# A change to a kernel

A Trainium2 kernel in raw Bass. Each change is traced through the code before it is run; then its result is given, and at the end why.

## The inputs

From the reference program:

~~~python
D_MODEL = 1024
BATCH = 1
SEQ = 1024
DEPTH = 1
CHUNK = 64
N_MIXERS = 2
D_FF = 2816
N_Q_HEADS = 16
N_KV_HEADS = 4
HEAD_DIM = 64
GQA_GROUP = N_Q_HEADS // N_KV_HEADS
Q_DIM = N_Q_HEADS * HEAD_DIM
KV_DIM = N_KV_HEADS * HEAD_DIM
QKV_DIM = Q_DIM + 2 * KV_DIM
WINDOW = 128
WINDOW_CHUNKS = WINDOW // CHUNK
N_PREV_CHUNKS = WINDOW_CHUNKS - 1
KEY_SPAN = WINDOW_CHUNKS * CHUNK
EXPAND = 2
D_INNER = EXPAND * D_MODEL
SSM_HEAD_DIM = 64
SSM_HEADS = D_INNER // SSM_HEAD_DIM
SSM_GROUPS = 8
HEADS_PER_GROUP = SSM_HEADS // SSM_GROUPS
D_STATE = 128
CONV_WIDTH = 4
CONV_DIM = D_INNER + 2 * SSM_GROUPS * D_STATE
IN_PROJ_DIM = D_INNER + CONV_DIM + SSM_HEADS
DT_MIN = 0.001
DT_MAX = 0.1
NORM_EPS = 1e-6
kernel_name = "hybrid_swa_sink_mamba2_macaron"
_drawn_inputs = setup_inputs
def setup_inputs(seed: int = 0) -> dict:
    key = jax.random.key(seed)
    ks = iter(jax.random.split(key, 40))
    n_attn = (DEPTH + N_MIXERS - 1) // N_MIXERS
    n_ssm = (DEPTH + N_MIXERS - 2) // N_MIXERS
    f32 = jnp.float32
    def nrm(shape, fan_in):
        return jax.random.normal(next(ks), shape, f32) * fan_in ** -0.5
    def gain(shape):
        return 1.0 + 0.02 * jax.random.normal(next(ks), shape, f32)
    def small(shape, s=0.01):
        return s * jax.random.normal(next(ks), shape, f32)
    x = jax.random.normal(next(ks), (BATCH, SEQ, D_MODEL), f32)
    u = jax.random.uniform(next(ks), (n_ssm, SSM_HEADS), f32)
    dt0 = jnp.exp(u * (math.log(DT_MAX) - math.log(DT_MIN)) + math.log(DT_MIN))
    dt_bias = dt0 + jnp.log(-jnp.expm1(-dt0))
    a_log = jnp.log(jax.random.uniform(next(ks), (n_ssm, SSM_HEADS), f32, 1.0, 16.0))
    return {
        "x": x,
        "ffn1_norm": gain((DEPTH, D_MODEL)),
        "ffn1_w_gate": nrm((DEPTH, D_MODEL, D_FF), D_MODEL),
        "ffn1_w_up": nrm((DEPTH, D_MODEL, D_FF), D_MODEL),
        "ffn1_w_down": nrm((DEPTH, D_FF, D_MODEL), D_FF),
        "mix_norm": gain((DEPTH, D_MODEL)),
        "ffn2_norm": gain((DEPTH, D_MODEL)),
        "ffn2_w_gate": nrm((DEPTH, D_MODEL, D_FF), D_MODEL),
        "ffn2_w_up": nrm((DEPTH, D_MODEL, D_FF), D_MODEL),
        "ffn2_w_down": nrm((DEPTH, D_FF, D_MODEL), D_FF),
        "attn_w_qkv": nrm((n_attn, D_MODEL, QKV_DIM), D_MODEL),
        "attn_b_qkv": small((n_attn, QKV_DIM)),
        "attn_sinks": small((n_attn, N_Q_HEADS), 0.5),
        "attn_w_o": nrm((n_attn, Q_DIM, D_MODEL), Q_DIM),
        "attn_b_o": small((n_attn, D_MODEL)),
        "ssm_w_in": nrm((n_ssm, D_MODEL, IN_PROJ_DIM), D_MODEL),
        "ssm_conv_w": nrm((n_ssm, CONV_WIDTH, CONV_DIM), CONV_WIDTH),
        "ssm_conv_b": small((n_ssm, CONV_DIM)),
        "ssm_dt_bias": dt_bias,
        "ssm_a_log": a_log,
        "ssm_d": gain((n_ssm, SSM_HEADS)),
        "ssm_norm": gain((n_ssm, D_INNER)),
        "ssm_w_out": nrm((n_ssm, D_INNER, D_MODEL), D_INNER),
        "final_norm": gain((D_MODEL,)),
    }
def setup_inputs(seed=0):
    import zlib
    import numpy as np
    out = dict(_drawn_inputs(seed))
    spreads = {}
    factors = {'ffn1_norm': 6.908,
     'mix_norm': 8.0,
     'ffn2_norm': 21.663,
     'attn_b_qkv': 5.3,
     'attn_sinks': 8.0,
     'attn_b_o': 46.32,
     'final_norm': 8.441}
    for name, (base, spread) in spreads.items():
        noise = np.random.default_rng([zlib.crc32(name.encode()), seed]).standard_normal(out[name].shape)
        drawn = base * np.exp(spread * noise) if base else spread * noise
        out[name] = __import__('jax').numpy.asarray(drawn.astype(out[name].dtype))
    for name, factor in factors.items():
        out[name] = (out[name] * factor).astype(out[name].dtype)
    return out
~~~

## The kernel

This version passes the check below. Parts that the changes do not touch are left out, as marked.

~~~python
from contextlib import ExitStack
import concourse.bass as bass
from concourse import mybir
P = 128
T, D, F = 1024, 1024, 2816
TT, KD = T // P, D // P
HALF = 512
GROUP = 2 * P
GROUPS = F // GROUP
HEADS, KV_HEADS, DH, CHUNK = 16, 4, 64, 64
KV_DIM = KV_HEADS * DH
EPS = 1e-6
RING = 4
TURN_LAG = 3
KB = 1024
F32, F32R = mybir.dt.float32, mybir.dt.float32r
ALU, ACT, AX = mybir.AluOpType, mybir.ActivationFunctionType, mybir.AxisListType
A11, A12, S2, S3, S1, A22, S4, A21 = range(8)
PRODUCTS = 7
HI_BEFORE = [0, 2, 6, 4, 8, 10, 12]
LO_BEFORE = [0, 2, 8, 4, 6, 10, 12]
SUM_BEFORE = {S3: 0, S2: 2, S1: 4, A22: 6}
# ... lines 23 to 28 stand in the diff
OWN = GROUPS - SPLITS
FINAL_ORDER = [0, 1, 4, 2, 5, 3, 6]
TURN_AFTER = [70, 71, 73, 75]
DOWN_SUM_AT = [9, 10, 11, 12, 13, 14, 15, 16, 18, 19, 20]
DOWN_TO = [(0, 0), (0, 0), (1, 0), (1, 1), (1, 1), (1, 0), (0, 1)]
QKV_UNITS = 4 + 10
O_UNITS = 16
R_QKV = 0
R_O = R_QKV + 2 * QKV_UNITS
S_QKV = 0
S_O = S_QKV + 24
N_FFN1, N_MIX, N_FFN2, N_FINAL = 0, TT, 2 * TT, 3 * TT
N_FFN = [N_FFN1, N_FFN2]
QKV_TILES = [("v", 0, 0), ("v", 1, 0)] + [t for i in range(2)
                                          for t in [("k", i, 0)] + [("q", i, e) for e in range(4)]]
QKV_SLOT = [1, 3, 5]
Q_SLOT = {(0, 0): 4, (0, 1): 0, (1, 0): 2, (1, 1): 4}
SPLIT_AHEAD = [[16], [17], [18], [19, 20], [21], [22], [23], []]
FORMS = 32
TURNED = 16
SUM_FORMS = [S2, S3, S1, S4]
FORMS_FOR = {A11: 8, A12: 8, S2: 20, S3: 24, S1: 28, A22: 16, S4: 32}
def o_group(group):
    return group // 4, group % 4 // 2, group % 2
def o_slots(group):
    if group % 2 == 0:
        return 1, 3
    return (0, 5) if group < 4 else (4, 5)
def split_place(q, n):
    if not q or n < LAST_PRODUCT:
        return n % SPLITS, n - SPLITS if n >= SPLITS else None
    if n < LAST_PRODUCT + OWN:
        return SPLITS + n - LAST_PRODUCT, None
    return (n - OWN) % SPLITS, n - GROUPS
def split_loads(q, n):
    r = split_place(q, n)[0]
    if r >= SPLITS:
# ... lines 66 to 72 left out
    before = [n for n in range(r) if ring_bank(n) == ring_bank(r)]
# ... lines 74 to 91 left out
def slots_before(q, g0):
    return 14 * (GROUPS * q + g0) - 6 * (q + 1)
# ... lines 94 to 101 left out
def trunk(nc, x, ffn1_norm, ffn1_w_gate, ffn1_w_up, ffn1_w_down, mix_norm, ffn2_norm,
# ... lines 103 to 107 left out
    x_res = at("x_res", 0, [P, TT, D])
# ... lines 109 to 123 left out
    stage = [at("stage_g", 144, [P, KD, GROUP]), at("stage_u", 152, [P, KD, GROUP])]
# ... lines 125 to 162 left out
    with ctx:
# ... lines 164 to 167 left out
        banks = [bank(f"bank{n}") for n in range(8)]
# ... lines 169 to 172 left out
        gate_up_loaded = sem("gate_up_loaded")
# ... lines 174 to 183 left out
        slot_hi = sem("slot_hi")
        slot_sum = sem("slot_sum")
        slot_ready = sem("slot_ready")
        gate_up_done = sem("gate_up_done")
# ... lines 188 to 207 left out
        form_kept = sem("form_kept")
# ... lines 209 to 240 left out
        def h_of(q, m):
            j = m - N_FFN[q]
            return x_res[:, tile_of(m), :] if j < 4 else hn[:, j - 4, :]
        def kept(q, form, j):
            return x_res[:, tile_of(N_FFN[q] + j), form * HALF:(form + 1) * HALF]
# ... lines 246 to 259 left out
        def _(sp):
# ... lines 261 to 266 left out
            def load_stage(q, column):
                for m, weights in enumerate((gates[q], ups[q])):
                    sp.dma_start(stage[m][:, :, :],
                                 weights[:, bass.ds(column, GROUP)].rearrange("(k p) c -> p k c", p=P)
                                 ).then_inc(gate_up_loaded, 16)
            def load_x(source, t):
                sp.dma_start(x_res[:, t, :], source[t * P:(t + 1) * P, :]).then_inc(x_loaded[t], 16)
            def spill_x(t):
                sp.wait_ge(ring_free, RING + R_O + O_UNITS * (t // 4 + 1) - (3 - t % 4))
                sp.dma_start(x_mid[t * P:(t + 1) * P, :], x_res[:, t, :]).then_inc(spilled[t], 16)
            def load_down_w(q, r, c):
                two, dh = [(0, 0), (1, 0), (0, 1), (1, 1)][r]
                g = slice(4 * c, min(4 * c + 4, GROUPS))
                rows = downs[q].rearrange("(g two p) n -> two p g n", two=2, p=P)
                sp.dma_start(down_w[r][:, g, :], rows[two][:, g, dh * HALF:(dh + 1) * HALF]
                             ).then_inc(down_w_loaded[r][c], 16)
            def store_hidden(q, i, g0, form):
                b = BUF_OF[form]
                sp.dma_start(hidden_forms[q][bass.ds(i * P + (form * GROUPS + g0) * P, P), :], buf[b][:, :]
                             ).then_inc(buf_stored[b], 16)
            def stores(q, i, g0, part):
                n = 4 * (GROUPS * q + g0)
                if part == 0:
                    sp.wait_ge(hidden_done, nth(i, 4, n + 1))
                    store_hidden(q, i, g0, A11)
                elif part == 1:
                    sp.wait_ge(hidden_done, nth(i, 4, n + 2))
                    store_hidden(q, i, g0, A22)
                else:
                    sp.wait_ge(hidden_summed, nth(i, 4, n + 1))
                    store_hidden(q, i, g0, S1)
                    sp.wait_ge(hidden_summed, nth(i, 4, n + 2))
                    store_hidden(q, i, g0, S3)
                    sp.wait_ge(hidden_summed, nth(i, 4, n + 3))
                    store_hidden(q, i, g0, S2)
                    sp.wait_ge(hidden_done, nth(i, 4, n + 4))
                    store_hidden(q, i, g0, A12)
                    sp.wait_ge(hidden_summed, nth(i, 4, n + 4))
# ... lines 305 to 310 stand in the diff
                                 ).then_inc(buf_stored[BUF_OF[form]], 16)
                for n, (form, b) in enumerate(((A11, 0), (A12, 1), (None, 2), (A22, 3))):
                    if form is not None:
                        sp.wait_ge(hidden_done, 4 * GROUPS * q + n + 1)
                        store(form, hidden_first[q][b][:, :])
                for n, form in enumerate((S1, S3, S2, S4)):
                    sp.wait_ge(hidden_summed, 4 * GROUPS * q + n + 1)
                    store(form, buf[BUF_OF[form]][:, :])
            def group(q, i, g0, first=False):
                if first:
                    sp.wait_ge(slot_sum, 8 * others_before(q, 2))
                    sp.wait_ge(slot_ready, slots_before(q, 1) + FIRST_BEFORE[S4] + 2)
                else:
                    sp.wait_ge(slot_ready, nth(i, 14, slots_before(q, g0 + 1)))
                load_stage(q, i * GROUP + (g0 + 1) * GROUP)
                for part in range(3):
                    stores(q, i, g0, part)
            def load_a(q, n):
                p, g = divmod(n, GROUPS)
                r = split_place(q, n)[0]
                sp.dma_start(a_raw[r][:, :], hidden_forms[q][(p * GROUPS + g) * P:(p * GROUPS + g + 1) * P, :]
                             ).then_inc(a_loaded[r], 16)
            def feed_forward(q, source):
                first_group(q)
                group(q, 0, 1, first=True)
                with sp.Fori(0, GROUPS - 3) as i:
                    group(q, i, 2)
                before = steps_before(q, GROUPS - 1)
                sp.wait_ge(gate_up_done, before + 4)
                for c in range(3):
                    load_down_w(q, B11, c)
                stores(q, 0, GROUPS - 1, 0)
                sp.wait_ge(gate_up_done, before + 8)
                sp.wait_ge(buf_stored[BUF_OF[A11]], 16 * (GROUPS * q + SPLITS))
                for n in range(SPLITS):
                    load_a(q, n)
                stores(q, 0, GROUPS - 1, 1)
                sp.wait_ge(gate_up_done, before + 12)
# ... lines 349 to 351 left out
                sp.wait_ge(gate_up_done, before + 14)
                for n in range(SPLITS, STEPS):
# ... lines 354 to 365 left out
                    if n in (7, 9, 11, 13, 24, 26, 28, 30):
                        half, j = divmod([7, 9, 11, 13, 24, 26, 28, 30].index(n), 4)
# ... lines 368 to 442 left out
        def _(pool):
# ... lines 444 to 449 left out
            for t in range(TT):
                pool.wait_ge(hn_done, N_MIX + t + 1)
                pool.tensor_tensor(x_res[:, t, :], x_res[:, t, :], b_o_row[:, :], ALU.add).then_inc(b_o_added, 1)
# ... lines 453 to 457 left out
                    pool.wait_ge(probs_zeroed, b + 1 if b < 8 else b - 5)
                pool.tensor_tensor(probs[:, b % 4], probs[:, b % 4],
                                   soft_inv[:, b % 4, :].rearrange("p (j o) -> p j o", o=1).broadcast_to([P, 4, P]),
                                   ALU.mult).then_inc(probs_ready, 1)
        @block.tensor
        def _(pe):
            def three_passes(psum, parts, first, last):
                mm = None
                for n, ((w_hi, w_lo), (m_hi, m_lo)) in enumerate(parts):
                    for v, (lhs, rhs) in enumerate(((w_hi, m_hi), (w_hi, m_lo), (w_lo, m_hi))):
                        mm = pe.matmul(psum, lhs, rhs, start=(first and n == 0 and v == 0),
                                       stop=(last and n == len(parts) - 1 and v == 2),
                                       skip_group_check=True)
                return mm
            def columns(slot_, half, ks):
                return [((w_k[:, slot_, 0, k, :], w_k[:, slot_, 1, k, :]),
                         (hT[:, half, 0, k, :], hT[:, half, 1, k, :]))
                        for k in ks]
            def turn_block(q, v):
                form, j = form_of(v)
                m = N_FFN[q] + (4 + j if form in (A21, A22) else j)
                before = turned_before(q, v)
                if before is not None and before < 8:
                    pe.wait_ge(form_kept, 8 * q + before + 1)
                elif before is not None:
                    pe.wait_ge(form_ready, FORMS * q + before + 1)
                    pe.wait_ge(form_summed, form_summed_at(q, S2, (before - 8) // 2))
                elif q and v == 0:
                    pe.wait_ge(o_ready, 16)
                elif q and v == 8:
                    pe.wait_ge(ring_free, RING + R_O + 2 * O_UNITS)
                if v == 0 and not q:
                    pe.wait_ge(ident_ready, 2)
                pe.wait_ge(hn_done, m + 1)
                half = 0 if form in (A11, A21) else HALF
                for k in range(4):
# ... lines 494 to 502 stand in the diff
                if p in (4, 6):
                    pe.wait_ge(hidden_done, 4 * GROUPS * q + (1 if p == 4 else 2))
                three_passes(banks[m if p in (0, 1, 4, 5) else 2 + m][:, :],
                             [((slot[q][b][m][:, 0, kt, :], slot[q][b][m][:, 1, kt, :]),
                               (forms[:, FORM_AT[form], 0, kt, :], forms[:, FORM_AT[form], 1, kt, :]))
                              for kt in range(4)], p % 2 == 0, p % 2 == 1).then_inc(gate_up_done, 1)
            def gate_up_step(q, i, g0, k, m, first=False):
                others = others_before(q, g0)
                x_bank, y_bank = m, 2 + m
                if first:
                    pe.wait_ge(slot_ready, slots_before(q, 1) + FIRST_BEFORE[k] + m + 1)
                    pe.wait_ge(form_ready, FORMS * q + FORMS_FOR[k])
                else:
                    pe.wait_ge(slot_ready, nth(i, 14, slots_before(q, g0) + LO_BEFORE[k] + m + 1))
                if k in (0, 1) and first:
                    pe.wait_ge(hidden_done, 4 * GROUPS * q + (3 if k == 0 else 4))
                elif k == 0:
                    pe.wait_ge(hidden_done if m else silu_done, nth(i, 4, 4 * (GROUPS * q + g0)))
                elif k == 1:
                    pe.wait_ge(block_summed, nth(i, 6, 6 * others - 1 + m))
                elif k in (2, 4, 6):
                    pe.wait_ge(part_copied, nth(i, 6, 6 * others + k - 1 + m))
                elif k in (3, 5):
                    pe.wait_ge(block_summed, nth(i, 6, 6 * others + k - 2 + m))
                three_passes(banks[y_bank if k in (1, 3, 5) else x_bank][:, :],
                             [((slot[q][k][m][:, 0, kt, :], slot[q][k][m][:, 1, kt, :]),
                               (forms[:, k, 0, kt, :], forms[:, k, 1, kt, :])) for kt in range(4)],
                             k in (0, 1, 3), k in (1, 5, 6)).then_inc(gate_up_done, 1)
            def group(q, i, g0):
                for k in range(PRODUCTS):
                    for m in range(2):
                        gate_up_step(q, i, g0, k, m)
            def blocks(q, first, last):
# ... lines 536 to 543 stand in the diff
                plain_step(q, 2, 0)
                blocks(q, 10, 12)
                plain_step(q, 2, 1)
                blocks(q, 12, 14)
                plain_step(q, 3, 0)
                blocks(q, 14, 16)
                plain_step(q, 3, 1)
                for p in range(4, 8):
                    for m in range(2):
                        plain_step(q, p, m)
                for k in range(PRODUCTS):
                    for m in range(2):
                        gate_up_step(q, 0, 1, k, m, True)
            def down_tile(q, n, j):
                p, g = divmod(n, GROUPS)
                r = split_place(q, n)[0]
                rows = slice(j * P, (j + 1) * P)
                if g == 0 and p >= 2:
                    pe.wait_ge(down_free, 28 * q + 4 * (p - 2) + j + 1)
                mm = three_passes(banks[4 * (1 - p % 2) + j][:, :],
                                  [((a_ring[r][:, 0, rows], a_ring[r][:, 1, rows]),
                                    (b_ring[r][:, 0, :], b_ring[r][:, 1, :]))],
                                  g == 0 and p in (0, 1, 3), g == GROUPS - 1 and p in (1, 5, 6))
                if g == GROUPS - 1:
                    mm.then_inc(down_full, 1)
                elif j == 3 and (n < LAST_PRODUCT or not q):
                    mm.then_inc(down_step, 1)
            def down(q, between):
                for n in range(STEPS if between else LAST_PRODUCT):
                    if n == GROUPS:
                        pe.wait_ge(silu_done, 4 * GROUPS * (q + 1))
                        pe.wait_ge(hidden_done, 4 * GROUPS * (q + 1))
                        pe.wait_ge(block_summed, 6 * (GROUPS - 1) * (q + 1))
                    pe.wait_ge(down_ready, 2 * STEPS * q + 2 * (n + 1))
                    for j in range(4):
                        down_tile(q, n, j)
                    if between and n in TURN_AFTER:
                        between(TURN_AFTER.index(n))
# ... lines 582 to 592 left out
            def turn(t):
# ... lines 594 to 598 left out
                for k in range(KD):
                    mm = pe.transpose(banks[2 * (t % 2) + k // 4][:, (k % 4) * P:(k % 4 + 1) * P],
                                      hn[:, t % 4, k * P:(k + 1) * P], ident[:, :])
                mm.then_inc(turned, 1)
            def keep_clock(count):
                for _ in range(count):
                    pe.matmul(banks[0][:, 0:P], ident[:, :], ident[:, :], start=True, stop=True)
# ... lines 606 to 612 left out
            def v_unit(half, j):
# ... lines 614 to 619 left out
                three_passes(banks[ring_bank(r)][:, 0:KV_DIM],
# ... lines 621 to 623 left out
            def qk_unit(half, j, part=None):
# ... lines 625 to 629 left out
                mm = three_passes(banks[ring_bank(r)][:, :], columns(QKV_SLOT[j % 3], half, ks),
                                  part != 1, part != 0)
                if part != 0:
                    mm.then_inc(ring_full, 1)
            def o_unit(half, n):
# ... lines 635 to 642 left out
                three_passes(banks[ring_bank(r)][:, :],
# ... lines 644 to 647 left out
            def scores(u):
# ... lines 649 to 652 left out
                for cc in range(2):
                    c = 2 * (4 * half + j) + cc
                    for pair in range(2):
                        col = (2 * cc + pair) * P
                        for s in range(2):
                            rows = slice(64 * s, 64 * s + 64)
                            lhs = q_T[half, i][rows, 2 * j + cc, 2 * pair:2 * pair + 2, :].rearrange("p e q -> p (e q)")
                            if c == 0:
                                for n in range(2):
                                    mm = pe.matmul(banks[score_bank(u, s)][:, col + 64 * n:col + 64 * n + 64], lhs,
                                                   k_T[rows, i, 0:64], start=True, stop=True)
                            else:
                                mm = pe.matmul(banks[score_bank(u, s)][:, col:col + P], lhs,
                                               k_T[rows, i, 64 * (c - 1):64 * (c + 1)], start=True, stop=True)
                            if cc == 1 and pair == 1:
                                mm.then_inc(scores_done, 1)
            def turn_probs(u):
                for s in range(2):
# ... lines 671 to 680 left out
                    for block_ in range(4):
                        mm = pe.transpose(banks[2 + s][:, block_ * P:(block_ + 1) * P], probs[:, b % 4, block_, :], ident[:, :])
                    mm.then_inc(probs_turned, 1)
            def times_v(u):
# ... lines 685 to 690 left out
                for cc in range(2):
                    cols = slice(cc * 256, (cc + 1) * 256)
                    for s in range(2):
                        mm = pe.matmul(banks[output_bank(u)][DH * s:DH * (s + 1), cols],
                                       v_at[:, 2 * t + cc, i * P + DH * s:i * P + DH * (s + 1)],
                                       probs_T[:, u % 2, s, cols], start=True, stop=True)
                mm.then_inc(pv_done, 1)
# ... lines 698 to 747 left out
        def _(act):
            def hi_of(stage_, slot_view):
                act.activation(slot_view, stage_, ACT.Copy).then_inc(proj_hi, 1)
            def square_to(m, dst):
# ... lines 752 to 755 left out
                act.activation(dst, x_res[:, tile_of(m), :], ACT.Square,
# ... lines 757 to 764 left out
            def form_hi_of(q, v):
                form, j = form_of(v)
                if v < 8:
                    act.wait_ge(form_kept, 8 * q + v + 1)
                    src = kept(q, form, j)
                elif v < TURNED:
                    act.wait_ge(form_turned, TURNED * q + v + 1)
                    src = banks[turn_bank(q, v)][:, :]
# ... lines 773 to 779 left out
                if v == 28:
                    act.wait_ge(gate_up_done, steps_before(q, 1) - 2)
                act.activation(forms[:, FORM_AT[form], 0, :, j * P:(j + 1) * P],
                               src.rearrange("p (k c) -> p k c", k=4), ACT.Copy).then_inc(form_hi, 1)
            def keep(q, v):
                act.wait_ge(form_turned, TURNED * q + v + 1)
                act.activation(kept(q, *form_of(v)), banks[turn_bank(q, v)][:, :], ACT.Copy).then_inc(form_kept, 1)
# ... lines 787 to 790 left out
            def plain_hi(q, b):
                for m in range(2):
                    act.wait_ge(gate_up_loaded, 32 * (GROUPS * q + 1))
                    if q and b < 2:
                        act.wait_ge(pv_done, 16)
                    elif q and b == 2:
                        act.wait_ge(proj_ready, S_O + 16)
                    elif b == 3:
                        act.wait_ge(hn_done, N_FFN[q] + 6)
                        if q:
                            act.wait_ge(spilled[4], 16)
                            act.wait_ge(spilled[5], 16)
                    src = stage[m][:, 4 * (b % 2):4 * (b % 2) + 4, P * (b // 2):P * (b // 2) + P]
                    act.activation(slot[q][b][m][:, 0, :, :], src, ACT.Copy).then_inc(slot_hi, 1)
            def plain_silu(q, c):
                act.wait_ge(gate_up_done, steps_before(q, 1) - 16 + 4 * c + 3)
# ... lines 807 to 809 left out
                act.activation(hidden_first[q][c][:, :], banks[2 * (c % 2)][:, :], ACT.Silu).then_inc(silu_done, 1)
            def slot_hi_of(q, i, g0, k, first=False):
                for m in range(2):
                    if k in (0, 1, 6):
                        act.wait_ge(gate_up_loaded, nth(i, 32, 32 * (GROUPS * q + g0 + 1)))
                        if not first:
                            act.wait_ge(gate_up_done, nth(i, 14, steps_before(q, g0 - 1) + 2 * k + m + 1))
                        elif k == 6:
                            act.wait_ge(form_ready, FORMS * (q + 1))
                        else:
                            act.wait_ge(gate_up_done, steps_before(q, 1) - 16 + 2 * (4 + k) + m + 1)
                        src = stage[m][:, 0 if k == 0 else 4:4 if k == 0 else 8, P if k == 6 else 0:GROUP if k == 6 else P]
# ... lines 822 to 825 left out
                    act.activation(slot[q][k][m][:, 0, :, :], src, ACT.Copy).then_inc(slot_hi, 1)
            def copy_part(q, i, g0, c):
                n = GROUPS * q + g0
                k, m = divmod(c, 2)
                act.wait_ge(gate_up_done, nth(i, 14, steps_before(q, g0) + 4 * k + m + 1))
# ... lines 831 to 833 left out
                act.activation(buf[c][:, :], banks[m][:, :], ACT.Copy).then_inc(part_copied, 1)
# ... lines 835 to 838 left out
            def silu_last(q, i, g0):
                n = GROUPS * q + g0
                act.wait_ge(gate_up_done, nth(i, 14, steps_before(q, g0) + 13))
                act.wait_ge(buf_stored[6], nth(i, 16, 16 * n))
                act.activation(buf[6][:, :], banks[0][:, :], ACT.Silu).then_inc(silu_done, 1)
# ... lines 844 to 865 left out
                copy_part(q, i, g0, 2)
                copy_part(q, i, g0, 3)
                if not last:
                    slot_hi_of(q, i, g0 + 1, 0)
                    slot_hi_of(q, i, g0 + 1, 1)
                copy_part(q, i, g0, 4)
                copy_part(q, i, g0, 5)
                silu_block(q, i, g0, 1)
                if not last:
                    slot_hi_of(q, i, g0 + 1, 3)
                    slot_hi_of(q, i, g0 + 1, 2)
                else:
                    down_hi_of(q, 0)
                    down_hi_of(q, 1)
                silu_block(q, i, g0, 2)
                if not last:
                    slot_hi_of(q, i, g0 + 1, 4)
                else:
                    down_hi_of(q, 2)
                    down_hi_of(q, 3)
                silu_last(q, i, g0)
                if not last:
                    slot_hi_of(q, i, g0 + 1, 5)
                    slot_hi_of(q, i, g0 + 1, 6)
                else:
                    down_hi_of(q, 4)
                    down_hi_of(q, 5)
            def first_groups(q):
                m = N_FFN[q] + 4
                def square(j):
                    if q:
                        act.wait_ge(ring_free, RING + R_O + 2 * O_UNITS - (3 - j))
                        if j == 0:
                            act.wait_ge(pv_done, 16)
                    else:
                        act.wait_ge(x_loaded[tile_of(m + j)], 16)
                    square_to(m + j, hn[:, j, :])
# ... lines 903 to 910 stand in the diff
                root(m)
                square(1)
                root(m + 1)
                plain_hi(q, 2)
                square(2)
# ... lines 916 to 921 stand in the diff
                plain_silu(q, 0)
                his(12, 16)
                plain_silu(q, 1)
                his(16, 24)
                slot_hi_of(q, 0, 1, 0, True)
                plain_silu(q, 2)
                slot_hi_of(q, 0, 1, 1, True)
                his(24, 32)
                plain_silu(q, 3)
                slot_hi_of(q, 0, 1, 2, True)
                slot_hi_of(q, 0, 1, 3, True)
                slot_hi_of(q, 0, 1, 6, True)
                slot_hi_of(q, 0, 1, 5, True)
                act.wait_ge(form_ready, FORMS * q + FORMS_FOR[S1])
                group(q, 0, 1, first=True)
            def feed_forward(q):
                first_groups(q)
                with act.Fori(0, GROUPS - 3) as i:
                    group(q, i, 2)
                group(q, 0, GROUPS - 1, last=True)
            act.wait_ge(started, 1)
            act.activation(stat[:, ROOT, 0:1], stat[:, RSTD, 0:1], ACT.Sqrt)
            for j in range(4):
                act.wait_ge(x_loaded[tile_of(j)], 16)
                square_to(j, junk[:, :])
                root(j)
            keep_and_split(0, 0, 3)
            feed_forward(0)
            loads = [0, 0]
            def hi_qkv(n):
                loads[n % 2] += 32 if QKV_TILES[n % 12][0] == "q" else 16
                act.wait_ge(qkv_loaded[n % 2], loads[n % 2])
                if n >= 3:
                    act.wait_ge(ring_full, qkv_done(n - 3))
                hi_of(stage_qkv[:, n % 2], w_k[:, QKV_SLOT[n % 3], 0])
            def norm_back(t):
# ... lines 958 to 960 left out
                for h in range(2):
                    act.activation(hT[:, t // 4, 0, 4 * h:4 * h + 4, (t % 4) * P:(t % 4 + 1) * P],
                                   banks[2 * (t % 2) + h][:, :].rearrange("p (k c) -> p k c", k=4), ACT.Copy
# ... lines 964 to 1007 left out
            def exps(u):
                half, i, j = u // 8, u % 8 // 4, u % 4
                for s in range(2):
# ... lines 1011 to 1017 left out
                    for n in range(4):
                        lo = 64 if n in first else 0
                        act.activation(probs[:, b % 4, n, lo:], banks[score_bank(u, s)][:, n * P + lo:(n + 1) * P], ACT.Exp,
# ... lines 1021 to 1024 left out
            def take_probs(u):
                for s in range(2):
# ... lines 1027 to 1030 left out
                    act.activation(probs_T[:, u % 2, s, :], banks[2 + s][:, :], ACT.Copy).then_inc(probs_T_ready, 1)
            def take_outputs(u):
                half, i, j = u // 8, u % 8 // 4, u % 4
                act.wait_ge(pv_done, u + 1)
                act.activation(
                    hT[:, half, 0, 4 * i:4 * i + 4, j * P:(j + 1) * P].rearrange("p e (c q) -> p e c q", c=2),
                    banks[output_bank(u)][:, :].rearrange("p (c e q) -> p e c q", c=2, e=4), ACT.Copy).then_inc(o_hi_done, 1)
# ... lines 1038 to 1097 left out
            def square_half(j, dh):
# ... lines 1099 to 1106 left out
                act.activation(junk_mix[:, dh * HALF:(dh + 1) * HALF], x_res[:, j, dh * HALF:(dh + 1) * HALF], ACT.Square,
# ... lines 1108 to 1131 left out
        def _(dve):
# ... lines 1133 to 1160 left out
            def normed(m, dst):
                dve.wait_ge(norm_w_loaded, 16 * (m // TT + 1))
                dve.wait_ge(rstd_done, m + 1)
                dve.scalar_tensor_tensor(out=dst, in0=x_res[:, tile_of(m), :], scalar=stat[:, RSTD, m % 4:m % 4 + 1],
# ... lines 1165 to 1172 left out
                dve.tensor_scalar(first_half[:, 1, :], first_half[:, 0, :], 1.0 / D, EPS, ALU.mult, ALU.add
                                  ).then_inc(half_summed, 1)
            def weigh_last():
                dve.wait_ge(norm_w_loaded, 16 * (N_FINAL // TT + 1))
                dve.wait_ge(stored[3], 16)
                dve.tensor_tensor(hn[:, 3, 0:HALF], x_res[:, 3, 0:HALF], norm_w[:, 0:HALF], ALU.mult
                                  ).then_inc(last_weighted, 1)
            def finish():
                m = N_FINAL + TT - 1
                dve.wait_ge(rstd_done, m + 1)
                dve.scalar_tensor_tensor(out=hn[:, 3, HALF:D], in0=x_res[:, 3, HALF:D], scalar=stat[:, RSTD, 3:4],
                                         in1=norm_w[:, HALF:D], op0=ALU.mult, op1=ALU.mult).then_inc(last_finished, 1)
            def form_lo_of(q, v):
                form, j = form_of(v)
                dve.wait_ge(form_hi, FORMS * q + v + 1)
                if v < 8:
                    src = kept(q, form, j)
                else:
                    src = banks[turn_bank(q, v)][:, :] if v < TURNED else form_raw(q, form, j)
                rows = slice(j * P, (j + 1) * P)
                dve.tensor_tensor(forms[:, FORM_AT[form], 1, :, rows], src.rearrange("p (k c) -> p k c", k=4),
                                  forms[:, FORM_AT[form], 0, :, rows].bitcast(F32), ALU.subtract).then_inc(form_ready, 1)
            def form_sums(q, j):
                a21, a22 = banks[turn_bank(q, 8 + 2 * j)][:, :], banks[turn_bank(q, 9 + 2 * j)][:, :]
                dve.wait_ge(form_kept, 8 * q + j + 1)
                dve.wait_ge(form_turned, TURNED * q + 8 + 2 * j + 2)
                dve.tensor_tensor(form_raw(q, S3, j), kept(q, A11, j), a21, ALU.subtract).then_inc(form_summed, 1)
                dve.wait_ge(form_summed, form_summed_at(q, S3, j))
                if q and j == 0:
                    dve.wait_ge(pv_done, 16)
                dve.tensor_tensor(form_raw(q, S2, j), a22, form_raw(q, S3, j), ALU.subtract).then_inc(form_summed, 1)
            def form_last_sums(q, j):
                dve.wait_ge(form_summed, form_summed_at(q, S2, j))
                dve.tensor_tensor(form_raw(q, S1, j), kept(q, A11, j), form_raw(q, S2, j), ALU.add
                                  ).then_inc(form_summed, 1)
                dve.wait_ge(form_kept, 8 * q + 4 + j + 1)
                dve.tensor_tensor(form_raw(q, S4, j), kept(q, A12, j), form_raw(q, S2, j), ALU.subtract
# ... lines 1210 to 1216 stand in the diff
            def plain_hidden(q, c):
                dve.wait_ge(silu_done, 4 * GROUPS * q + c + 1)
                dve.wait_ge(gate_up_done, steps_before(q, 1) - 16 + 4 * c + 4)
                h = hidden_first[q][c][:, :]
                dve.tensor_tensor(h, h, banks[2 * (c % 2) + 1][:, :], ALU.mult).then_inc(hidden_done, 1)
            def plain_sums(q, part):
                n = 4 * GROUPS * q
                h11, h12, h21, h22 = hidden_first[q]
                if part == 0:
                    dve.wait_ge(hidden_done, n + 4)
                    dve.wait_ge(form_ready, FORMS * q + FORMS_FOR[S1])
                    dve.tensor_tensor(buf[0][:, :], h21[:, :], h22[:, :], ALU.add).then_inc(hidden_summed, 1)
                    dve.tensor_tensor(buf[4][:, :], h11[:, :], h21[:, :], ALU.subtract).then_inc(hidden_summed, 1)
                else:
                    dve.wait_ge(hidden_summed, n + 1)
                    dve.tensor_tensor(buf[2][:, :], buf[0][:, :], h11[:, :], ALU.subtract).then_inc(hidden_summed, 1)
                    dve.wait_ge(hidden_summed, n + 3)
                    dve.tensor_tensor(buf[3][:, :], h12[:, :], buf[2][:, :], ALU.subtract).then_inc(hidden_summed, 1)
            def slot_sums(q, i, g0, k, first=False):
                n = GROUPS * q + g0
                sums = 8 * others_before(q, g0)
                for m in range(2):
                    b11, b12 = stage[m][:, 0:4, 0:P], stage[m][:, 0:4, P:GROUP]
                    b21, b22 = stage[m][:, 4:8, 0:P], stage[m][:, 4:8, P:GROUP]
                    dve.wait_ge(gate_up_loaded, nth(i, 32, 32 * (n + 1)))
                    if not first:
                        dve.wait_ge(gate_up_done, nth(i, 14, steps_before(q, g0 - 1) + 2 * k + m + 1))
                    elif k in (2, 3):
                        dve.wait_ge(gate_up_done, steps_before(q, 1) - 16 + 2 * (4 + k) + m + 1)
                    elif k == 5:
                        dve.wait_ge(form_ready, FORMS * (q + 1))
                    else:
                        dve.wait_ge(hidden_summed, 4 * n)
                        for form in (A11, A12, A22):
                            dve.wait_ge(buf_stored[BUF_OF[form]], 16 * n)
                    if k == 3:
# ... lines 1253 to 1262 left out
            def slot_lo_of(q, i, g0, k, first=False):
                for m in range(2):
                    dve.wait_ge(slot_hi, nth(i, 14, slots_before(q, g0) + (FIRST_BEFORE if first else HI_BEFORE)[k] + m + 1))
                    if k in (0, 1, 6):
                        src = stage[m][:, 0 if k == 0 else 4:4 if k == 0 else 8, P if k == 6 else 0:GROUP if k == 6 else P]
                    else:
                        src = raw[q][k][m][:, :, :]
                    dve.tensor_tensor(slot[q][k][m][:, 1, :, :], src, slot[q][k][m][:, 0, :, :].bitcast(F32),
                                      ALU.subtract).then_inc(slot_ready, 1)
            def sum_block(q, i, g0, c, m):
                b = [0, 4, 2][c] + m
                dve.wait_ge(part_copied, nth(i, 6, 6 * others_before(q, g0) + b + 1))
                dve.wait_ge(gate_up_done, nth(i, 14, steps_before(q, g0) + [3, 7, 11][c] + m))
                dve.tensor_tensor(buf[b][:, :], buf[b][:, :], banks[2 + m][:, :], ALU.add).then_inc(block_summed, 1)
            def hidden(q, i, g0, c):
# ... lines 1278 to 1283 left out
                else:
                    dve.wait_ge(gate_up_done, nth(i, 14, steps_before(q, g0) + 14))
                    dve.tensor_tensor(buf[6][:, :], buf[6][:, :], banks[1][:, :], ALU.mult).then_inc(hidden_done, 1)
# ... lines 1287 to 1327 left out
            def add_down(q, p, j):
# ... lines 1329 to 1335 left out
                cols = x_res[:, t, dh * HALF:(dh + 1) * HALF]
                dve.scalar_tensor_tensor(out=cols, in0=banks[4 * (1 - p % 2) + j][:, :], scalar=0.5, in1=cols,
# ... lines 1338 to 1352 left out
                hidden(q, i, g0, 1)
                if first:
                    slot_sums(q, i, g0 + 1, 3)
                    slot_sums(q, i, g0 + 1, 2)
                if not last:
                    slot_sums(q, i, g0 + 1, 4)
                else:
                    down_lo_of(q, 0)
                    down_lo_of(q, 1)
                sum_block(q, i, g0, 2, 0)
                if not last:
                    slot_lo_of(q, i, g0 + 1, 3)
                sum_block(q, i, g0, 2, 1)
                hidden(q, i, g0, 2)
                if not last:
                    slot_sums(q, i, g0 + 1, 5)
                hidden_sums(q, i, g0)
                if not last:
                    slot_lo_of(q, i, g0 + 1, 4)
                else:
                    down_lo_of(q, 2)
                    down_lo_of(q, 3)
                hidden(q, i, g0, 3)
                hidden_last_sum(q, i, g0)
                if not last:
                    slot_lo_of(q, i, g0 + 1, 2)
                    slot_lo_of(q, i, g0 + 1, 5)
                    slot_lo_of(q, i, g0 + 1, 6)
                else:
                    down_lo_of(q, 4)
                    down_lo_of(q, 5)
            def first_groups(q, before):
                m = N_FFN[q] + 4
                def los(first, last):
                    for v in range(first, last):
                        form_lo_of(q, v)
# ... lines 1389 to 1396 stand in the diff
                before(1)
                scale(0)
                plain_lo(q, 2)
                before(2)
                scale(1)
                before(3)
                scale(2)
# ... lines 1404 to 1409 stand in the diff
                plain_hidden(q, 0)
                los(12, 16)
                form_sums(q, 2)
                form_sums(q, 3)
                plain_hidden(q, 1)
                los(16, 24)
                slot_lo_of(q, 0, 1, 0, True)
                plain_hidden(q, 2)
                slot_lo_of(q, 0, 1, 1, True)
                for j in range(4):
                    form_last_sums(q, j)
                los(24, 32)
                plain_hidden(q, 3)
                slot_sums(q, 0, 1, 3, True)
                slot_sums(q, 0, 1, 2, True)
                plain_sums(q, 0)
                slot_sums(q, 0, 1, 5, True)
                slot_lo_of(q, 0, 1, 2, True)
                plain_sums(q, 1)
                slot_lo_of(q, 0, 1, 3, True)
                slot_lo_of(q, 0, 1, 6, True)
                slot_lo_of(q, 0, 1, 5, True)
                slot_sums(q, 0, 1, 4, True)
                group(q, 0, 1, first=True)
            def feed_forward(q, before):
                first_groups(q, before)
                with dve.Fori(0, GROUPS - 3) as i:
                    group(q, i, 2)
                group(q, 0, GROUPS - 1, last=True)
                for n in range(SPLITS, 72):
                    if n % GROUPS == SPLITS and n > SPLITS:
                        for j in range(4):
                            add_down(q, n // GROUPS - 1, j)
                    if n in DOWN_SUM_AT:
                        down_sum(q, "T3", DOWN_SUM_AT.index(n))
                    down_lo_of(q, n)
                    if n in DOWN_SUM_AT:
                        down_sum(q, "T2", DOWN_SUM_AT.index(n))
# ... lines 1448 to 1474 left out
            def norm_back(t):
                for h in range(2):
                    dve.wait_ge(hT_hi_done, 2 * t + h + 1)
                    rows = slice((t % 4) * P, (t % 4 + 1) * P)
                    ins = dve.tensor_tensor(hT[:, t // 4, 1, 4 * h:4 * h + 4, rows],
                                            banks[2 * (t % 2) + h][:, :].rearrange("p (k c) -> p k c", k=4),
                                            hT[:, t // 4, 0, 4 * h:4 * h + 4, rows].bitcast(F32), ALU.subtract)
                ins.then_inc(hT_ready, 1)
            def take_v(half, j):
                r = R_QKV + half * QKV_UNITS + j
                dve.wait_ge(ring_full, r + 1)
                dve.tensor_tensor(v_at[:, 2 * (4 * half + j) + 1, :], banks[ring_bank(r)][:, 0:KV_DIM],
                                  v_bias[:, :], ALU.add).then_inc(ring_free, 1)
            def take_qk(half, j):
# ... lines 1489 to 1491 left out
                src = banks[ring_bank(r)][:, :]
# ... lines 1493 to 1537 left out
            def maxima(u):
                half, i, j = u // 8, u % 8 // 4, u % 4
                for s in range(2):
# ... lines 1541 to 1546 left out
                    step(dve.tensor_reduce(soft[:, TOP, b % 4, :], banks[score_bank(u, s)][:, :].rearrange("p (j k) -> p j k", j=4),
# ... lines 1548 to 1559 left out
            def take_output(u):
# ... lines 1561 to 1564 left out
                dve.tensor_tensor(heads(1), banks[output_bank(u)][:, :].rearrange("p (c e q) -> p e c q", c=2, e=4),
# ... lines 1566 to 1569 left out
            def add_o(half, n):
# ... lines 1571 to 1573 left out
                cols = x_res[:, 4 * half + n % 4, dh * HALF:(dh + 1) * HALF]
                dve.scalar_tensor_tensor(out=cols, in0=banks[ring_bank(r)][:, :], scalar=1.0, in1=cols,
# ... lines 1576 to 1678 left out
~~~

## The check

Each version is built for the chip and then run in the instruction-level simulator with its race detector on. The run must end, and the outputs must be finite and agree with the reference within bounds. A version can fail by a data race, a semaphore race, a deadlock, NaN or inf, wrong values, a read of memory that it has not written, or a refusal by the build. The simulator fills memory that was never written with NaN and refuses most reads of bytes that still belong to an earlier tile.

## Change 1, to the kernel above

~~~diff
--- before.py
+++ after.py
@@ -23,6 +23,7 @@
 FIRST_BEFORE = [0, 2, 4, 6, 12, 10, 8]
 FIRST_SUM = {S3: 0, S2: 2, A22: 4, S1: 6}
 PLAIN = [(A11, 0), (A12, 1), (A11, 2), (A12, 3), (A21, 0), (A22, 1), (A21, 2), (A22, 3)]
+PLAIN_SPLIT = [[1, 2, 3, 0], [0, 1, 2, 3]]
 STEPS = PRODUCTS * GROUPS
 SPLITS = 6
 LAST_PRODUCT = (PRODUCTS - 1) * GROUPS
@@ -305,6 +306,8 @@
                     store_hidden(q, i, g0, S4)
             def first_group(q):
                 sp.wait_ge(slot_ready, slots_before(q, 1))
+                if not q:
+                    sp.wait_ge(gate_up_done, 2)
                 load_stage(q, GROUP)
                 def store(form, src):
                     sp.dma_start(hidden_forms[q][form * GROUPS * P:(form * GROUPS + 1) * P, :], src
@@ -494,9 +497,16 @@
                     mm = pe.transpose(banks[turn_bank(q, v)][:, k * P:(k + 1) * P],
                                       h_of(q, m)[:, half + k * P:half + (k + 1) * P], ident[:, :])
                 mm.then_inc(form_turned, 1)
+            def first_step(m):
+                pe.wait_ge(gate_up_loaded, 32)
+                pe.wait_ge(form_kept, 4)
+                for kt in range(4):
+                    mm = pe.matmul(banks[m][:, :], stage[m][:, kt, 0:P], x_res[:, 4:8, kt * P:(kt + 1) * P],
+                                   start=kt == 0, stop=False, skip_group_check=True)
+                mm.then_inc(gate_up_done, 1)
             def plain_step(q, p, m):
                 form, b = PLAIN[p]
-                pe.wait_ge(slot_ready, slots_before(q, 1) - 8 + 2 * b + m + 1)
+                pe.wait_ge(slot_ready, slots_before(q, 1) - 8 + 2 * PLAIN_SPLIT[q].index(b) + m + 1)
                 pe.wait_ge(form_ready, FORMS * q + [4, 8, 8, 8, 16, 16, 16, 16][p])
                 if p == 0 and q:
                     pe.wait_ge(exp_done, 32)
@@ -536,8 +546,11 @@
                 for v in range(first, last):
                     turn_block(q, v)
             def first_groups(q):
-                plain_step(q, 0, 0)
-                plain_step(q, 0, 1)
+                for m in range(2):
+                    if q:
+                        plain_step(q, 0, m)
+                    else:
+                        first_step(m)
                 plain_step(q, 1, 0)
                 plain_step(q, 1, 1)
                 blocks(q, 8, 10)
@@ -903,8 +916,9 @@
                 def his(first, last):
                     for v in range(first, last):
                         form_hi_of(q, v)
-                plain_hi(q, 0)
-                if not q:
+                if q:
+                    plain_hi(q, 0)
+                else:
                     keep_and_split(q, 3, 8)
                 plain_hi(q, 1)
                 square(0)
@@ -916,6 +930,8 @@
                 root(m + 2)
                 his(8, 10)
                 plain_hi(q, 3)
+                if not q:
+                    plain_hi(q, 0)
                 square(3)
                 root(m + 3)
                 his(10, 12)
@@ -1210,7 +1226,7 @@
                                   ).then_inc(form_summed, 1)
             def plain_lo(q, b):
                 for m in range(2):
-                    dve.wait_ge(slot_hi, slots_before(q, 1) - 8 + 2 * b + m + 1)
+                    dve.wait_ge(slot_hi, slots_before(q, 1) - 8 + 2 * PLAIN_SPLIT[q].index(b) + m + 1)
                     src = stage[m][:, 4 * (b % 2):4 * (b % 2) + 4, P * (b // 2):P * (b // 2) + P]
                     dve.tensor_tensor(slot[q][b][m][:, 1, :, :], src, slot[q][b][m][:, 0, :, :].bitcast(F32),
                                       ALU.subtract).then_inc(slot_ready, 1)
@@ -1389,8 +1405,9 @@
                 def scale(j):
                     rstd(m + j)
                     normed_form(q, 4 + j)
-                plain_lo(q, 0)
-                if not q:
+                if q:
+                    plain_lo(q, 0)
+                else:
                     los(3, 8)
                 plain_lo(q, 1)
                 before(0)
@@ -1404,6 +1421,8 @@
                 los(8, 10)
                 form_sums(q, 0)
                 plain_lo(q, 3)
+                if not q:
+                    plain_lo(q, 0)
                 los(10, 12)
                 form_sums(q, 1)
                 scale(3)
~~~

### Trace

1. Hunks in order.
   - `PLAIN_SPLIT` is added.
   - `first_group` on SP gains `gate_up_done >= 2` for q=0.
   - PE gains `first_step(m)`, which reads `stage[m]` and `x_res`, writes banks 0 and 1, and waits on `gate_up_loaded` and `form_kept`.
   - `plain_step` takes its `slot_ready` position from `PLAIN_SPLIT`.
   - PE `first_groups` uses `first_step` for q=0 in place of product 0.
   - ACT drops `plain_hi(0, 0)` from the front and places it after `plain_hi(q, 3)`.
   - `plain_lo` waits on `slot_hi` by `PLAIN_SPLIT`.
   - DVE moves `plain_lo(0, 0)` likewise.

2. Does the split order match the counts? For q=0, ACT issues b = 1, 2, 3, 0, and so does DVE. `PLAIN_SPLIT[0] = [1,2,3,0]` gives indices 0, 1, 2, 3. `slots_before(0,1)` is 14 - 6 = 8, so the waits are 1,2 for b=1; 3,4 for b=2; 5,6 for b=3; 7,8 for b=0. For q=1 the list is the identity, so those numbers are unchanged. `slot_hi` has ACT as its producer here and `slot_ready` has DVE, each in queue order, so the counts name the right slots.

3. Who reads `slot[0][0]`? `PLAIN` has (A11,0) at p=0 and (A21,0) at p=4. For q=0 only p=4 remains, and it waits for 7 and 8. The second group's `slot_hi_of(..., 0, True)` waits for `gate_up_done` at 16 - 16 + 8 + m + 1 = 9 + m, which is step p=4, m. The later overwrite of that slot therefore follows its only reader on PE.

4. Does `first_step` compute the same product? Old p=0 used `stage[m][:, 0:4, 0:P]`, split through slot 0, with form A11. The new `lhs` is `stage[m][:, kt, 0:P]`, the same columns. `form_hi_of` reads `kept(q, A11, j)` as "p (k c)" into `forms[..., k, j*P:(j+1)*P]`. Block kt of form A11 is thus, for j = 0..3, `x_res[:, tile_of(j), kt*P:(kt+1)*P]`. The new `rhs` equals it if `tile_of(j) = 4 + j` for q=0.

5. Is `tile_of` swapped there? Its body is left out. `finish` pairs m = N_FINAL + 7 with `x_res[:, 3, ...]`, so it is not plain m % 8 everywhere. For q=1, `square` waits on `ring_free` at the ends of tiles 4 to 7, and `plain_hi` b=3 waits for `spilled[4]` and `spilled[5]`, so there the late rows sit in tiles 4 to 7. `slot` is indexed by q, which fits a different placement for q=0. Nothing printed contradicts 4:8; the printed lines lean toward it without proving it.

6. Are the x bytes written when read? `form_kept >= 4` counts ACT copies in queue order. `form_sums` waits `8*q + j + 1` for A11 and `form_last_sums` waits `8*q + 4 + j + 1` for A12, so the first four copies are A11, j = 0..3. Later copies, v = 4..7, fill columns 512 to 1023, disjoint from columns 0 to 511 read here.

7. Are the stage bytes there? `gate_up_loaded >= 32` is both 16s of the first `load_stage`. The next load waits for `slot_ready` and now `gate_up_done >= 2`, so no later DMA can fill that count, and neither stage tile is overwritten before both raw reads end. PE's matmuls complete in program order, by the Trainium skill's TensorE page, and each increment is on the last of the four matmuls. The read is closed against the DMA.

8. Is the bank safe under a weaker wait? Old p=0 waited `form_ready >= 4`; the new one waits `form_kept >= 4`. Could a turned block still be unread in bank 0 or 1? In q=1 the wait `exp_done >= 32` stands at p=0, after the blocks v<8, which fits those blocks avoiding banks 0 and 1; p=2, the first user of banks 2 and 3, demands `form_ready` 8. The copies v<8 are the only direct readers of those banks, since `form_lo_of` takes `kept` for v<8. `turn_bank` is left out, but the printed waits show no pending reader of banks 0 and 1. `keep_clock` writes bank 0 from PE itself.

9. `start=kt == 0` clears the bank's bits at the first matmul, and the other three have `start=False`. Then p=1 has `first` = (1 % 2 == 0) = False and adds into the same bank. The two m use different banks, so neither clears the other's bits, as the skill's PSUM page on zero regions requires. Each step increments `gate_up_done` once, so p=1, m=0 still makes 3, the value `plain_silu(0, 0)` waits for.

10. Operands: both come from SBUF and the output is one 2 KiB bank of 512 fp32 columns. The moving access has 4 blocks of 128 with a step of one tile row, 512 elements in all. Partitions come from dim 0. `x_res` is transposed directly against `ident` and subtracted with `bitcast(F32)` forms, so an unsplit fp32 read is consistent; fp32 products are no coarser than the three-pass form. The output is 2-D and `rhs` 3-D, with equal counts; the Trainium skill does not say that this is refused.

11. Cycles? `first_step` needs `form_kept` 4. ACT now reaches `keep_and_split(0, 3, 8)` without an earlier slot copy, and its copies need turned blocks that PE emits before or between its own `form_kept` waits. ACT then does b=1, 2, 3, 0; the late `plain_hi(0, 0)` waits only for `gate_up_loaded >= 32`, already met. DVE's `plain_lo(0, 0)` waits `slot_hi` 7 and 8, and ACT issues those before `square(3)` and `his(10, 12)`, while DVE reaches `los(10, 12)` afterwards. PE needs 7 and 8 only at p=4, after blocks 10 to 15. ACT's `his(12, 16)` follows `plain_silu(0, 0)`, which of PE's steps needs only p=1. SP's new wait is met before p=1. No cycle appears.

12. Later overwrites of the kept columns: SP reaches the `load_x` range after `gate_up_done` at `before + 14`, past the first steps. DVE's `form_last_sums` follows `plain_hidden(0, 2)`, which waits on `gate_up_done`. The new PE reader is ordered before any such writer.

13. Weighing. No certain fault is found. The riskiest new access is PE's raw read of `x_res[:, 4:8, ...]`; `pe.wait_ge(form_kept, 4)` closes its timing, and its tile range rests on the unprinted `tile_of`. The stage reuse is closed by `sp.wait_ge(gate_up_done, 2)`. The residual risks are a wrong tile range, or a builder objection to the 3-D moving operand. The forecast is a pass.

Verdict before the run: it passes the check (chance of passing: 82 in 100).

### Result

The version passed the check. It also gave the right result on a Trainium2 chip.

## Why change 1 passed

A near version failed with a semaphore race:

~~~text
SemaphoreRace: PE (I-1214) waits for semaphore $118 gate_up_loaded >= 16, which can be met by SP (I-199) (incremented it to 16) and also by SP (I-200) (incremented it to 32): on hardware the wait may pass after either.
~~~

From that version to this one:

~~~diff
--- before.py
+++ after.py
@@ -499,5 +499,5 @@
                 mm.then_inc(form_turned, 1)
             def first_step(m):
-                pe.wait_ge(gate_up_loaded, 16 * (m + 1))
+                pe.wait_ge(gate_up_loaded, 32)
                 pe.wait_ge(form_kept, 4)
                 for kt in range(4):
~~~

The easiest place to break is PE's new raw read of `stage[m]` in `first_step`. `load_stage` issues two DMAs, gate into `stage[0]` and up into `stage[1]`, and both do `.then_inc(gate_up_loaded, 16)`. The line `pe.wait_ge(gate_up_loaded, 32)` holds for both m: 32 is reached only when both transfers have given their full 16.

The near version had `16 * (m + 1)`, which is 16 for m=0. The message says that PE (I-1214)'s wait for 16 can be met by SP (I-199) or by SP (I-200); these are likely the gate and up loads. The rule comes from the message and from the Trainium skill's DMA page: sharing a queue does not order a later DMA's write after an earlier DMA's write, and two in flight on one semaphore can fill each other's count. So 16 does not show that `stage[0]` has landed. What the near version would do on a chip: not run.

The other end is held by `sp.wait_ge(gate_up_done, 2)` before `load_stage(q, GROUP)`. Both `first_step` calls must finish before `stage` is overwritten, and no third load can enter the 32. For the x operand, `pe.wait_ge(form_kept, 4)` covers the four copies.

The trace in hindsight. The forecast was right. Step 7 decided it: `gate_up_loaded >= 32` is both 16s, and the reload waits for 2 steps. Recounted: `slots_before(0, 1)` is 14 - 6 = 8, so the split waits run 1 to 8; `plain_silu(0, 0)` needs step 3, which is p=1, m=0. Step 3 took `steps_before(0, 1)` as 16 and steps 5, 6, 8 and 12 leaned on `tile_of`, `form_of`, `turn_bank` and the `load_x` loop, all in left-out lines. The pass settles step 5's tile range 4:8 and step 10's doubt over the 3-D moving operand for this version, and the right result on the chip agrees. Step 7 did not say that a wait for 16 would race, though its count shows why 32 is needed.

To carry over. When a new reader waits on a semaphore that two DMAs in flight both increment, check that it waits for the sum of both increments, and that the next pair of loads into the same tiles is held until that reader has finished.
